# Input layer norm: how ScalarE and VectorE share the transposed PSUM banks when building the high and low parts of the activations

A Trainium2 kernel in raw Bass, reviewed for correctness before it was run.

## The reference

~~~python
import math
import jax, jax.numpy as jnp
from jax import lax
import numpy as np
D_MODEL = 1024
BATCH = 1
SEQ = 512
DEPTH = 1
DEC_BATCH = 8
DEC_SEQ = 4
PAST_LEN = 256
PAGE_SIZE = 128
HEAD_DIM = 64
H_A = 6
H_B = 6
C_GROUPS = 4
C_GROUP_DIM = 64
W_A = H_A * HEAD_DIM
W_B = H_B * HEAD_DIM
W_C = C_GROUPS * C_GROUP_DIM
MIX_WIDTH = W_A + W_B + W_C
IN_WIDTH = 3 * W_A + 3 * W_B + 2 * W_C
MOBA_BLOCK = 256
MOBA_TOPK = 3
MOBA_QBLOCK = 64
SB_QBLOCK = 128
CHUNK = 128
D_FF = 4 * D_MODEL
DEEPNORM_ALPHA = (2 * DEPTH) ** 0.25
DEEPNORM_BETA = (8 * DEPTH) ** -0.25
LN_EPS = 1e-5
kernel_name = 'hymba_moba_stickbreak_gmlp_deepnorm_step'
def layer_norm(x, g, b):
    xf = x.astype(jnp.float32)
    mu = xf.mean(-1, keepdims=True)
    var = jnp.square(xf - mu).mean(-1, keepdims=True)
    return ((xf - mu) * lax.rsqrt(var + LN_EPS) * g + b).astype(x.dtype)
def alibi_slopes(n):
    def pow2(m):
        start = 2.0 ** (-8.0 / m)
        return [start ** (i + 1) for i in range(m)]
    p = 2 ** int(math.floor(math.log2(n)))
    s = pow2(p)
    if p < n:
        s = s + pow2(2 * p)[0::2][: n - p]
    return jnp.asarray(np.array(s, dtype=np.float32))
def moba_attention(q, k, v, q_pos, slopes, q_block):
    Bn, H, Q, D = q.shape
    L = k.shape[2]
    n_blk = -(-L // MOBA_BLOCK)
    pad = n_blk * MOBA_BLOCK - L
    k = jnp.pad(k, ((0, 0), (0, 0), (0, pad), (0, 0)))
    v = jnp.pad(v, ((0, 0), (0, 0), (0, pad), (0, 0)))
    kb = k.reshape(Bn, H, n_blk, MOBA_BLOCK, D)
    vb = v.reshape(Bn, H, n_blk, MOBA_BLOCK, D)
    k_mean = kb.astype(jnp.float32).mean(3)
    k_sel = min(MOBA_TOPK, n_blk)
    scale = HEAD_DIM ** -0.5
    blk_ids = jnp.arange(n_blk)
    offs = jnp.arange(MOBA_BLOCK)
    bi = jnp.arange(Bn)[:, None, None]
    hi = jnp.arange(H)[None, :, None]
    def attend(args):
        qc, pc = args
        qb = pc.shape[0]
        cur = pc // MOBA_BLOCK
        gate = jnp.einsum('bhqd,bhnd->bhqn', qc.astype(jnp.float32), k_mean)
        gate = jnp.where(blk_ids[None, :] < cur[:, None], gate, -jnp.inf)
        _, top = lax.top_k(gate, k_sel)
        sel_ok = top < cur[:, None]
        cur_b = jnp.broadcast_to(cur[:, None], (Bn, H, qb, 1))
        blocks = jnp.concatenate([top, cur_b], -1)
        ok = jnp.concatenate([sel_ok, jnp.ones(cur_b.shape, bool)], -1)
        ns = blocks.shape[-1]
        flat = blocks.reshape(Bn, H, qb * ns)
        kg = kb[bi, hi, flat].reshape(Bn, H, qb, ns, MOBA_BLOCK, D)
        vg = vb[bi, hi, flat].reshape(Bn, H, qb, ns, MOBA_BLOCK, D)
        kpos = blocks[..., None] * MOBA_BLOCK + offs
        s = jnp.einsum('bhqd,bhqnsd->bhqns', qc, kg).astype(jnp.float32) * scale
        dist = (pc[:, None, None] - kpos).astype(jnp.float32)
        s = s - slopes[:, None, None, None] * dist
        mask = ok[..., None] & (kpos <= pc[:, None, None])
        s = jnp.where(mask, s, -jnp.inf)
        p = jax.nn.softmax(s.reshape(Bn, H, qb, ns * MOBA_BLOCK), axis=-1)
        p = p.reshape(Bn, H, qb, ns, MOBA_BLOCK).astype(v.dtype)
        return jnp.einsum('bhqns,bhqnsd->bhqd', p, vg)
    nq = Q // q_block
    qs = q.reshape(Bn, H, nq, q_block, D).transpose(2, 0, 1, 3, 4)
    ps = q_pos.reshape(nq, q_block)
    out = lax.map(attend, (qs, ps))
    return out.transpose(1, 2, 0, 3, 4).reshape(Bn, H, Q, D)
def stick_breaking_attention(q, k, v, q_pos, q_block):
    Bn, H, Q, D = q.shape
    L = k.shape[2]
    kpos = jnp.arange(L)
    scale = HEAD_DIM ** -0.5
    def attend(args):
        qc, pc = args
        z = jnp.einsum('bhqd,bhld->bhql', qc, k).astype(jnp.float32) * scale
        before = kpos[None, :] < pc[:, None]
        log_keep = jnp.where(before, jax.nn.log_sigmoid(-z), 0.0)
        after = lax.cumsum(log_keep, axis=3, reverse=True) - log_keep
        a = jnp.where(before, jnp.exp(jax.nn.log_sigmoid(z) + after), 0.0)
        return jnp.einsum('bhql,bhld->bhqd', a.astype(v.dtype), v)
    nq = Q // q_block
    qs = q.reshape(Bn, H, nq, q_block, D).transpose(2, 0, 1, 3, 4)
    ps = q_pos.reshape(nq, q_block)
    out = lax.map(attend, (qs, ps))
    return out.transpose(1, 2, 0, 3, 4).reshape(Bn, H, Q, D)
def chunk_spatial_gating(u, v, w_s, b_s):
    Bn, T, G, gd = v.shape
    n = min(T, CHUNK)
    w = jnp.tril(w_s[:, :n, :n])
    vc = v.reshape(Bn, T // n, n, G, gd)
    mix = jnp.einsum('gts,bcsgd->bctgd', w, vc) + jnp.transpose(b_s[:, :n])[:, :, None]
    return u * mix.reshape(Bn, T, G, gd)
def gather_pages(cache_l, page_table):
    g = cache_l[page_table]
    return g.reshape(g.shape[0], g.shape[1] * g.shape[2], g.shape[3], g.shape[4])
def hybrid_layer(h, past, q_pos, moba_qb, sb_qb, slopes, w_in, w_out, w_s, b_s,
                 lnc_g, lnc_b, ln1_g, ln1_b, w_ff1, w_ff2, ln2_g, ln2_b):
    Bn, T, _ = h.shape
    z = h @ w_in
    sizes = (W_A, W_A, W_A, W_B, W_B, W_B, W_C, W_C)
    splits = [sum(sizes[: i + 1]) for i in range(len(sizes) - 1)]
    qa, ka, va, qb, kb, vb, uc, vc = jnp.split(z, splits, axis=-1)
    qa = qa.reshape(Bn, T, H_A, HEAD_DIM)
    ka = ka.reshape(Bn, T, H_A, HEAD_DIM)
    va = va.reshape(Bn, T, H_A, HEAD_DIM)
    qb = qb.reshape(Bn, T, H_B, HEAD_DIM)
    kb = kb.reshape(Bn, T, H_B, HEAD_DIM)
    vb = vb.reshape(Bn, T, H_B, HEAD_DIM)
    if past is None:
        fka, fva, fkb, fvb = ka, va, kb, vb
    else:
        pka, pva, pkb, pvb = past
        fka = jnp.concatenate([pka, ka], axis=1)
        fva = jnp.concatenate([pva, va], axis=1)
        fkb = jnp.concatenate([pkb, kb], axis=1)
        fvb = jnp.concatenate([pvb, vb], axis=1)
    bhld = lambda t: t.transpose(0, 2, 1, 3)
    o_a = moba_attention(bhld(qa), bhld(fka), bhld(fva), q_pos, slopes, moba_qb)
    o_b = stick_breaking_attention(bhld(qb), bhld(fkb), bhld(fvb), q_pos, sb_qb)
    uc = jax.nn.gelu(uc).reshape(Bn, T, C_GROUPS, C_GROUP_DIM)
    vc = layer_norm(jax.nn.gelu(vc).reshape(Bn, T, C_GROUPS, C_GROUP_DIM), lnc_g, lnc_b)
    o_c = chunk_spatial_gating(uc, vc, w_s, b_s)
    mixed = jnp.concatenate([
        o_a.transpose(0, 2, 1, 3).reshape(Bn, T, W_A),
        o_b.transpose(0, 2, 1, 3).reshape(Bn, T, W_B),
        o_c.reshape(Bn, T, W_C)], axis=-1)
    h = layer_norm(DEEPNORM_ALPHA * h + mixed @ w_out, ln1_g, ln1_b)
    f = jnp.square(jax.nn.relu(h @ w_ff1)) @ w_ff2
    h = layer_norm(DEEPNORM_ALPHA * h + f, ln2_g, ln2_b)
    return h, (ka, va, kb, vb, vc.reshape(Bn, T, W_C))
def setup_inputs(seed: int = 0) -> dict:
    key = jax.random.key(seed)
    ks = jax.random.split(key, 24)
    n_pages = PAST_LEN // PAGE_SIZE
    n_used = DEC_BATCH * n_pages
    n_pool = n_used + n_used // 4
    f32 = jnp.float32
    nrm = lambda k, shape, s: jax.random.normal(k, shape, f32) * s
    cshape = (DEPTH, n_pool, PAGE_SIZE, H_A, HEAD_DIM)
    cshape_b = (DEPTH, n_pool, PAGE_SIZE, H_B, HEAD_DIM)
    page_table = jax.random.permutation(ks[6], n_pool)[:n_used].astype(jnp.int32).reshape(DEC_BATCH, n_pages)
    w_in = nrm(ks[7], (DEPTH, D_MODEL, IN_WIDTH), D_MODEL ** -0.5)
    col = jnp.arange(IN_WIDTH)
    is_value = ((col >= 2 * W_A) & (col < 3 * W_A)) | ((col >= 3 * W_A + 2 * W_B) & (col < 3 * W_A + 3 * W_B))
    w_in = w_in * jnp.where(is_value, DEEPNORM_BETA, 1.0).astype(f32)
    return {
        'x_prompt': nrm(ks[0], (BATCH, SEQ, D_MODEL), 1.0),
        'x_sample': nrm(ks[1], (DEC_BATCH, DEC_SEQ, D_MODEL), 1.0),
        'cache_k_a': nrm(ks[2], cshape, 1.0),
        'cache_v_a': nrm(ks[3], cshape, 1.0),
        'cache_k_b': nrm(ks[4], cshape_b, 1.0),
        'cache_v_b': nrm(ks[5], cshape_b, 1.0),
        'page_table': page_table,
        'ln_in_g': 1.0 + nrm(ks[8], (D_MODEL,), 0.02),
        'ln_in_b': nrm(ks[9], (D_MODEL,), 0.02),
        'w_in': w_in,
        'w_out': nrm(ks[10], (DEPTH, MIX_WIDTH, D_MODEL), MIX_WIDTH ** -0.5 * DEEPNORM_BETA),
        'w_spatial': nrm(ks[11], (DEPTH, C_GROUPS, CHUNK, CHUNK), CHUNK ** -0.5),
        'b_spatial': 1.0 + nrm(ks[12], (DEPTH, C_GROUPS, CHUNK), 0.1),
        'ln_c_g': 1.0 + nrm(ks[13], (DEPTH, C_GROUPS, C_GROUP_DIM), 0.02),
        'ln_c_b': nrm(ks[14], (DEPTH, C_GROUPS, C_GROUP_DIM), 0.02),
        'ln1_g': 1.0 + nrm(ks[15], (DEPTH, D_MODEL), 0.02),
        'ln1_b': nrm(ks[16], (DEPTH, D_MODEL), 0.02),
        'w_ff1': nrm(ks[17], (DEPTH, D_MODEL, D_FF), D_MODEL ** -0.5 * DEEPNORM_BETA),
        'w_ff2': nrm(ks[18], (DEPTH, D_FF, D_MODEL), D_FF ** -0.5 * DEEPNORM_BETA),
        'ln2_g': 1.0 + nrm(ks[19], (DEPTH, D_MODEL), 0.02),
        'ln2_b': nrm(ks[20], (DEPTH, D_MODEL), 0.02),
    }
def reference(x_prompt, x_sample, cache_k_a, cache_v_a, cache_k_b, cache_v_b, page_table,
              ln_in_g, ln_in_b, w_in, w_out, w_spatial, b_spatial, ln_c_g, ln_c_b,
              ln1_g, ln1_b, w_ff1, w_ff2, ln2_g, ln2_b):
    slopes = alibi_slopes(H_A)
    hp = layer_norm(x_prompt, ln_in_g, ln_in_b)
    hs = layer_norm(x_sample, ln_in_g, ln_in_b)
    pos_p = jnp.arange(SEQ, dtype=jnp.int32)
    pos_s = PAST_LEN + jnp.arange(DEC_SEQ, dtype=jnp.int32)
    st_p = []
    st_s = []
    for l in range(DEPTH):
        params = (w_in[l], w_out[l], w_spatial[l], b_spatial[l], ln_c_g[l], ln_c_b[l],
                  ln1_g[l], ln1_b[l], w_ff1[l], w_ff2[l], ln2_g[l], ln2_b[l])
        hp, sp = hybrid_layer(hp, None, pos_p, min(MOBA_QBLOCK, SEQ), min(SB_QBLOCK, SEQ), slopes, *params)
        past = (gather_pages(cache_k_a[l], page_table), gather_pages(cache_v_a[l], page_table),
                gather_pages(cache_k_b[l], page_table), gather_pages(cache_v_b[l], page_table))
        hs, ss = hybrid_layer(hs, past, pos_s, 1, DEC_SEQ, slopes, *params)
        st_p.append(sp)
        st_s.append(ss)
    k_a_prompt = jnp.stack([s[0] for s in st_p])
    v_a_prompt = jnp.stack([s[1] for s in st_p])
    k_b_prompt = jnp.stack([s[2] for s in st_p])
    v_b_prompt = jnp.stack([s[3] for s in st_p])
    k_a_sample = jnp.stack([s[0] for s in st_s])
    v_a_sample = jnp.stack([s[1] for s in st_s])
    k_b_sample = jnp.stack([s[2] for s in st_s])
    v_b_sample = jnp.stack([s[3] for s in st_s])
    v_c_sample = jnp.stack([s[4] for s in st_s])
    return (hp, hs, k_a_prompt, v_a_prompt, k_b_prompt, v_b_prompt,
            k_a_sample, v_a_sample, k_b_sample, v_b_sample, v_c_sample)
_drawn_inputs = setup_inputs
def setup_inputs(seed=0):
    import zlib
    import numpy as np
    out = dict(_drawn_inputs(seed))
    spreads = {}
    factors = {'b_spatial': 2.86,
     'ln_c_b': 2.917,
     'ln1_g': 7.824,
     'ln1_b': 7.8,
     'ln2_g': 8.055,
     'ln2_b': 8.361}
    for name, (base, spread) in spreads.items():
        noise = np.random.default_rng([zlib.crc32(name.encode()), seed]).standard_normal(out[name].shape)
        drawn = base * np.exp(spread * noise) if base else spread * noise
        out[name] = __import__('jax').numpy.asarray(drawn.astype(out[name].dtype))
    for name, factor in factors.items():
        out[name] = (out[name] * factor).astype(out[name].dtype)
    return out
~~~

## The kernel before

This version failed with a data race:

~~~text
PsumBankConflict: PSUM bank conflict (core 0): Activation READ(s_bank0) and the earlier DVE READ(s_bank0) both use PSUM bank 4, partitions 0-31, and nothing orders them: the earlier instruction is DVE instruction #19 and engine Activation is only synchronized with DVE instructions through #18. Two engines may not access one 2048-byte PSUM bank within the same 32-partition quadrant at the same time, reads included and whether or not their bytes overlap (here partitions 0-127 on DVE and 0-127 on Activation): the bank is one single-ported RAM per partition and the hardware does not arbitrate. On trn2 the NEFF runs to completion and NRT reports TRAINIUM_NC_ERROR_TYPE_PSUM_COLLISION (NRT_EXEC_COMPLETED_WITH_ERR, code 1004), a colliding read can return corrupted data and a colliding Activation or DVE write is mostly dropped; measured for every pairing of a PE write, an Activation read or write and a DVE read or write in one block, clean across quadrants and across banks. Order the two with a semaphore wait, or put them on different banks. (neuron-cc's scheduler fences such pairs, in a pass concourse does not run; Tile serializes the accesses to each PSUM bank.)
[cut]
~~~

Parts that the change does not touch are left out, as marked.

~~~python
from contextlib import ExitStack
import numpy as np
from concourse import mybir
ALU = mybir.AluOpType
ACT = mybir.ActivationFunctionType
AX_X = mybir.AxisListType.X
F32 = mybir.dt.float32
F32R = mybir.dt.float32r
I32 = mybir.dt.int32
P = 128
D_MODEL = 1024
KT = D_MODEL // P
SEQ = 512
NB = 8
NQ = 4
NS = NB * NQ
T = SEQ + NS
QT = SEQ // P
CUT = NS + 2 * P
WIDE = (T - CUT, CUT)
SAMPLES, PROMPT = slice(0, NS), slice(NS, T)
HD = 64
H = 6
PAIRS = H // 2
W_ATT = H * HD
GROUPS = 4
W_C = GROUPS * HD
PAST = 256
PAGE = 128
PAGES = PAST // PAGE
CHUNK = 128
D_FF = 4 * D_MODEL
SCALE = HD ** -0.5
ALPHA = 2 ** 0.25
EPS = 1e-5
MOBA_BLOCK = 256
MOBA_TOPK = 3
assert max(SEQ, PAST + NQ) <= 2 * MOBA_BLOCK and MOBA_TOPK >= 2
SLOPES = [0.25, 0.0625, 0.015625, 0.00390625, 0.5, 0.125]
NEG = -1e30
SK = PAST + NS
IN_UNITS = 22
OUT_UNITS = D_MODEL // P
FG = 4
NG = D_FF // (P * FG)
FF_UNITS = 2 * NG * FG
UNITS = IN_UNITS + OUT_UNITS + FF_UNITS
STAGE = 2
RING = 4
ITEMS = 2 * PAIRS * QT * 2
K_RING = 8
K_EARLY = 2
K_SLOT = (*range(8), 2, 3, 4, 5, 6, 7, 2, 3)
V_IN_KEYS = {(1, 2): 0, (1, 3): 1, (3, 0): 0, (3, 1): 1, (3, 2): 4, (3, 3): 5}
DVE_CENTRES = 4
X_ORDER = (QT, *range(QT))
C_TILE = (2, 3, 0, 1)
Y_ORDER = (0, 1, QT, 2, 3)
# ... lines 59 to 66 left out
CONST, CONSTS = _pack(("ident", P), ("below_neg", P), ("upto", P), ("mean", P))
S_CONST, S_CONSTS = _pack(("s_bias", 2 * SK), ("s_neg", 2 * SK), ("s_head", W_ATT),
                          ("s_pick", 16), ("s_chunk", NS))
S_ROWS = 4 * SK
def hybrid_layer(nc, x_prompt, x_sample, weights, cache_k_a, cache_v_a, cache_k_b, cache_v_b,
# ... lines 72 to 84 left out
    with ExitStack() as ctx:
        def sb(name, shape, dt=F32, to=None):
            return (to or ctx).enter_context(nc.sbuf_tensor(name, shape, dt))
        def sem(name):
            return ctx.enter_context(nc.semaphore(name))
        cst = sb("cst", [P, CONSTS])
        h_hi = sb("h_hi", [P, KT, T], F32R)
        h_lo = sb("h_lo", [P, KT, T], F32R)
        m_hi = sb("m_hi", [P, KT, T], F32R)
# ... lines 94 to 96 left out
        w_lo = sb("w_lo", [P, RING, KT * P], F32R)
        lnp = sb("lnp", [P, 4, KT])
        eps = sb("eps", [P, 1])
        warm = sb("warm", [P, 1])
# ... lines 101 to 114 left out
        xin = sb("xin", [P, QT + 1, D_MODEL], to=ph)
        x_n = sb("x_n", [P, KT, T], to=ph)
        dist = sb("dist", [P, SEQ], to=ph)
        x_st = sb("x_st", [P, QT + 1, 12], to=ph)
# ... lines 119 to 188 left out
        acc = ctx.enter_context(nc.psum_tensor("acc", [P, 4, 512], F32))
        s_bank = [ctx.enter_context(nc.psum_tensor(f"s_bank{j}", [P, 512], F32)) for j in range(2)]
        t_bank = ctx.enter_context(nc.psum_tensor("t_bank", [P, 512], F32))
        o_bank = ctx.enter_context(nc.psum_tensor("o_bank", [P, 512], F32))
# ... lines 193 to 208 left out
        x_norm, x_norm_dve = sem("x_norm"), sem("x_norm_dve")
        xt_ready = sem("xt_ready")
        xn_dve, xn_act = sem("xn_dve"), sem("xn_act")
        x_hi, x_lo = sem("x_hi"), sem("x_lo")
        w0_lo = sem("w0_lo")
        zeroed = sem("zeroed")
# ... lines 215 to 278 left out
        def x_step(q):
            hf, k = 1 - q // KT, q % KT
            bank = (s_bank[0], s_bank[1], t_bank, o_bank)[q % 4]
            return hf, k, bank[:, 0:WIDE[hf]], q % 4 == 3
        def first_bank(u, hf):
            return acc[:, 2 * (u % 2) + hf if u < 2 else hf, 0:WIDE[hf]]
# ... lines 285 to 289 left out
        OWN = (slice(0, HD), slice(HD, P))
        Q_PARTS = (slice(0, 2 * P), slice(2 * P, SEQ))
# ... lines 292 to 300 left out
        TURNS = [(0, 0), (0, 1), (1, 0), (1, 1), (2, 0), (2, 1), (3, 0), (4, 0), (3, 1), (4, 1)]
# ... lines 302 to 319 left out
        MLP_HEAD = [("up", 0), ("up", 1), ("down", 0)]
        MLP_BODY = [("up", 2), ("down", 1), ("up", 3), ("down", 2)]
        MLP_ROUNDS = (NG - 2) // 2
        MLP_TAIL = [("last", NG - 1)]
        UPS, DOWNS = FG, KT
# ... lines 325 to 329 left out
        OUT_ORDER = [(0, m) for m in range(RING)] + [(1, 0)] + [(0, m) for m in range(RING, KT)] \
            + [(1, m) for m in range(1, KT)]
        ACT0, DVE0 = act_reads(FF0), dve_reads(FF0)
        DVE_END = DVE0 + NG * (UPS + 2 * DOWNS)
# ... lines 334 to 348 left out
        def _(sp):
# ... lines 350 to 352 left out
            sp.dma_start(cst[:, at:at + n], consts[:, at:at + n]).then_inc(const_loaded, 16)
            sp.dma_start(lnp[:, :, :], ln_cols).then_inc(const_loaded, 16)
            for t in X_ORDER[2:]:
                sp.dma_start(x_rows_sb(t), x_rows[t]).then_inc(x_loaded[t], 16)
# ... lines 357 to 389 left out
                load_first(u)
            def load_values(gi, b4):
                for pg in range(PAGES):
                    y, grp = divmod(gi, 2)
                    sp.dma_start(values_of(gi, b4, pg),
                                 value_pages[y][pages[PAGES * (4 * grp + b4) + pg]]).then_inc(values_sem(gi, b4)[0], 16)
            sp.wait_ge(s_ready, ITEMS)
            sp.wait_ge(kv_turned, 3 * 2 * PAIRS)
            sp.wait_ge(z_copied, 2 * PAIRS)
            for n in range(4, K_RING):
                load_keys(n)
            load_values(0, 0)
            sp.wait_ge(p_scaled, ITEMS)
            sp.wait_ge(kv_out[0], 16 * 6)
            for b4 in range(1, 4):
                load_values(0, b4)
            sp.wait_ge(lo_done, IN_UNITS + RING)
            load_values(1, 0)
            load_values(1, 1)
            sp.wait_ge(s_scores_done, 1)
            load_values(1, 2)
            load_values(1, 3)
            for n in (8, 9):
                load_keys(n)
            sp.wait_ge(s_scores_done, 2)
            for n in (10, 11, 12, 13):
                load_keys(n)
            sp.wait_ge(s_values_done, 1)
            for b4 in range(4):
                load_values(2, b4)
            sp.wait_ge(s_scores_done, 3)
            for n in (14, 15):
                load_keys(n)
            load_values(3, 2)
            load_values(3, 3)
            sp.wait_ge(s_values_done, 2)
            load_values(3, 0)
            load_values(3, 1)
            for u in range(IN_UNITS + RING, FF0):
                load_first(u)
            def segment(kind, par, prev, c):
                for j in range(FG):
                    load_unit(c["unit"] + j, (FF0 + j) % STAGE, c["unit"] + (j - STAGE + 1))
            mlp(sp, segment)
            for j, row in enumerate((ln2_g, ln2_b)):
                sp.dma_start(ln2[:, j, :], row.to_broadcast([P, D_MODEL])).then_inc(ln2_loaded, 16)
            def store(o, j, done, count):
                t = Y_ORDER[o]
                dst = y_prompt[0, P * t:P * (t + 1), :] if t < QT else y_sample.rearrange("b t d -> (b t) d")
                sp.wait_ge(done, count)
                sp.dma_start(dst[:, 512 * j:512 * (j + 1)],
                             y_n[0:rows[t], o, 512 * j:512 * (j + 1)]).then_inc(y_written, 16)
            for n in range(5):
                store(n // 2, (1, 0)[n % 2], y_pool_done, n + 1)
            store(3, 0, y_dve_done, 1)
            store(3, 1, y_dve_done, 2)
            store(2, 0, y_pool_done, 6)
            store(4, 0, y_dve_done, 3)
            store(4, 1, y_dve_done, 4)
            sp.wait_ge(y_written, 16 * 2 * (QT + 1))
            for j in range(2):
                sp.wait_ge(kv_out[j], 16 * 6)
            sp.wait_ge(samples_written, 16 * 5)
        @block.gpsimd
        def _(pool):
            def lo_part(slot, stage, u):
                pool.wait_ge(hi_done, u + 1)
                for a in range(0, KT * P, 2 * P):
                    part = slice(a, a + 2 * P)
                    op = pool.tensor_tensor(w_lo[:, slot, part], w_raw[:, stage, part],
                                            w_hi[:, slot, part].bitcast(F32), ALU.subtract)
                op.then_inc(lo_done, 1)
            pool.memset(eps[:, :], EPS).then_inc(zeroed, 1)
            for y in range(2):
                pool.memset(qbd[y][:, :, :, :], 0.0).then_inc(zeroed, 1)
            pool.wait_ge(w_loaded[0], 16)
            pool.tensor_copy(w_hi[:, 0, :], w_raw[:, 0, :]).then_inc(hi_done, 1)
            pool.wait_ge(hi_done, 1)
            for a in range(4):
                part = slice(2 * P * a, 2 * P * (a + 1))
                pool.tensor_tensor(w_lo[:, 0, part], w_raw[:, 0, part], w_hi[:, 0, part].bitcast(F32),
                                   ALU.subtract).then_inc(w0_lo if a < 3 else lo_done, 1)
            lo_part(1, 1, 1)
            lo_part(2, 2 % STAGE, 2)
            pool.wait_ge(const2_loaded, 32)
            pool.tensor_copy(dist_r[:, :], dist[:, :]).then_inc(bias_ready, 1)
            for h in range(H):
                pool.tensor_scalar(sid_r[:, h, :], c_("ident"), SLOPES[h], None, ALU.mult).then_inc(bias_ready, 1)
            lo_part(3, 3 % STAGE, 3)
            pool.tensor_copy(id_r[:, :], c_("ident")).then_inc(bias_ready, 1)
            pool.tensor_copy(below_r[:, :], c_("below_neg")).then_inc(bias_ready, 1)
            def keep_samples(i):
                y, p = divmod(i, PAIRS)
                if i == 0:
                    pool.wait_ge(zeroed, 3)
                pool.wait_ge(acc_act, 3 * i + 3)
                pool.wait_ge(acc_dve, 3 * i + 3)
                for h in range(2):
                    r = slice(HD * h, HD * (h + 1))
                    pool.tensor_copy(qbd[y][r, :, p, 8 * p + NQ * h:8 * p + NQ * (h + 1)],
                                     z_q[i % 2][r, SAMPLES].rearrange("d (b q) -> d b q", q=NQ)).then_inc(q_copied, 1)
                    pool.wait_ge(q_copied, 2 * i + h + 1)
                pool.tensor_copy(k_new[y][:, p, :], z_kv[i % 2][:, 0, SAMPLES]).then_inc(z_copied, 1)
            for u in range(4, IN_UNITS + RING):
                lo_part(u % RING, u % STAGE, u)
                if u in (10, 12):
                    pool.wait_ge(s_const_loaded, 32)
                    a = 2 * ((u - 10) // 2)
                    src = c_("s_bias" if a == 0 else "s_neg")
                    pool.tensor_copy(sb_r[:, a:a + 2, :], src.rearrange("p (g k) -> p g k", k=SK)).then_inc(sb_ready, 1)
                if u >= 7 and (u - 7) % 3 == 0 and (u - 7) // 3 < 6:
                    pool.wait_ge(lo_done, u + 1)
                    keep_samples((u - 7) // 3)
            pool.wait_ge(m_ready, 6)
            pool.wait_ge(kv_out[0], 16 * 6)
            pool.wait_ge(kv_out[1], 16 * 6)
            for j, row in enumerate((lnc_g, lnc_b)):
                pool.dma_start(lnc[:, j, :], row.to_broadcast([P, W_C])).then_inc(g_loaded, 16)
            pool.dma_start(wsp[:, :, :], w_spatial).then_inc(g_loaded, 16)
            for g in range(GROUPS):
                j, g2 = divmod(g, 2)
                pool.dma_start(bsp[HD * g2:HD * (g2 + 1), j, :],
                               b_spatial[g:g + 1, :].to_broadcast([HD, CHUNK])).then_inc(g_loaded, 16)
            pool.wait_ge(wbd_zero, 1)
            for b in range(NB):
                pool.dma_start(wbd[NQ * b:NQ * (b + 1), :, NQ * b:NQ * (b + 1)],
                               w_spatial[0:NQ, :, 0:NQ]).then_inc(g_loaded, 16)
            pool.wait_ge(g_loaded, 16 * (3 + GROUPS + NB))
            for g in range(GROUPS):
                pool.tensor_tensor(wsp[:, g, :], wsp[:, g, :], c_("upto"), ALU.mult).then_inc(wsp_ready, 1)
                pool.tensor_tensor(wbd[:, g, :], wbd[:, g, :], c_("s_chunk", NS), ALU.mult).then_inc(wsp_ready, 1)
            for u in range(IN_UNITS + RING, FF0):
                pool.wait_ge(hi_done, u + 1)
                for a in range(0, KT * P, 2 * P):
                    part = slice(a, a + 2 * P)
                    op = pool.tensor_tensor(wo_lo[:, u - IN_UNITS - RING, part], w_raw[:, u % STAGE, part],
                                            wo_hi[:, u - IN_UNITS - RING, part].bitcast(F32), ALU.subtract)
                op.then_inc(lo_done, 1)
            for u in range(FF0, FF0 + RING):
                lo_part(u % RING, u % STAGE, u)
            pool.wait_ge(mean_copied, 2)
            for k in range(DVE_CENTRES, KT):
                pool.tensor_tensor(res[:, k, halves(1)], res[:, k, halves(1)], mean_b[:, halves(1)],
                                   ALU.subtract).then_inc(centred_pool, 1)
            pool.wait_ge(norm1_lo, 2 * KT)
            for k in range(KT):
                pool.tensor_scalar(res[:, k, :], res[:, k, :], lnp[:, 3, k:k + 1], ALPHA, ALU.add,
                                   ALU.mult).then_inc(res_scaled, 1)
            first = [True]
            def segment(kind, par, prev, c):
                if first[0]:
                    first[0] = False
                    return
                for j in range(FG):
                    lo_part((FF0 + j) % RING, (FF0 + j) % STAGE, c["unit"] + j)
            mlp(pool, segment)
            pool.wait_ge(ln2_loaded, 32)
            for n in range(6):
                o, j = n // 2, (1, 0)[n % 2]
                r, cols = rows[Y_ORDER[o]], slice(512 * j, 512 * (j + 1))
                y = y_n[0:r, o, cols]
                pool.wait_ge(y_copied, n + 1)
                pool.tensor_tensor(y, y, ln2[0:r, 0, cols], ALU.mult).then_inc(y_pool_scaled, 1)
                pool.wait_ge(y_pool_scaled, n + 1)
                pool.tensor_tensor(y, y, ln2[0:r, 1, cols], ALU.add).then_inc(y_pool_done, 1)
        @block.scalar
        def _(act):
            def hi_part(slot, stage, u, used, loaded):
                if used is not None:
                    act.wait_ge(half_done, used)
                act.wait_ge(w_loaded[stage], loaded)
                act.activation(w_hi[:, slot, :], w_raw[:, stage, :], ACT.Copy).then_inc(hi_done, 1)
            def hi_unit(u):
                hi_part(u % RING, u % STAGE, u, max(3, 2 * (u - RING + 1)), 16 * (u // STAGE + 1))
            act.wait_ge(zeroed, 1)
            act.activation(warm[:, :], eps[:, :], ACT.Sqrt)
            def x_std_step(o):
                t = X_ORDER[o]
                r = rows[t]
                act.wait_ge(x_stat, 3 * (o + 1))
                act.activation(x_sd[0:r, t:t + 1], x_mv[0:r, t, 1:2], ACT.Sqrt,
                               bias=eps[0:r, 0:1]).then_inc(x_std, 1)
            def x_normal(o, cols):
                t = X_ORDER[o]
                r = rows[t]
                act.wait_ge(x_factors, 2 * (o + 1))
                act.activation(xin[0:r, t, cols], xin[0:r, t, cols], ACT.Identity, bias=x_sh[0:r, t:t + 1],
                               scale=x_rs[0:r, t:t + 1]).then_inc(x_norm, 1)
            def x_high(q):
                hf, k, bank, own = x_step(q)
                act.wait_ge(xt_ready, q + 1)
                act.activation(h_hi[:, k, halves(hf)], bank, ACT.Identity, bias=lnp[:, 1, k:k + 1],
                               scale=lnp[:, 0, k:k + 1]).then_inc(x_hi, 1)
                if own:
                    act.activation(x_n[:, k, halves(hf)], bank, ACT.Identity, bias=lnp[:, 1, k:k + 1],
                                   scale=lnp[:, 0, k:k + 1]).then_inc(xn_act, 1)
            for o in range(2):
                x_std_step(o)
                x_normal(o, slice(0, D_MODEL))
            x_std_step(2)
            x_normal(2, slice(0, D_MODEL // 2))
            x_normal(2, slice(D_MODEL // 2, D_MODEL))
            x_std_step(3)
            act.wait_ge(const_loaded, 32)
            for q in range(2 * KT):
                x_high(q)
                if q == 1:
                    x_normal(3, slice(0, D_MODEL))
                if q in (3, 9, 13):
                    hi_part((1, 2, 3)[(3, 9, 13).index(q)], (1, 0, 1)[(3, 9, 13).index(q)],
                            (1, 2, 3)[(3, 9, 13).index(q)], None, (16, 32, 32)[(3, 9, 13).index(q)])
                if q == 4:
                    x_std_step(4)
            def read_half(u):
                i, j = divmod(u, 3)
                act.wait_ge(half_done, 2 * u + 1 if u >= 3 else (3, 4, 6)[u])
                src = acc[:, 0, 0:WIDE[0]] if u >= 3 else first_bank(u, 0)
                if u >= 18:
                    act.activation(z_c[:, C_TILE[u - 18], halves(0)], src, ACT.Copy).then_inc(acc_act, 1)
                    return
                if i >= 2 and j == 0:
                    act.wait_ge(z_copied, i - 1)
                    act.wait_ge(q_stack_lo, 8 * (i - 1))
                if i >= 2 and j == 1:
                    act.wait_ge(k_stack_lo, 2 * (i - 1))
                if j == 0:
                    act.activation(z_q[i % 2][:, halves(0)], src, ACT.Copy, scale=SCALE).then_inc(acc_act, 1)
                else:
                    act.activation(z_kv[i % 2][:, j - 1, halves(0)], src, ACT.Copy).then_inc(acc_act, 1)
            def stack_q_hi(i, part):
                cols = Q_PARTS[part]
                act.wait_ge(acc_act, 3 * i + 1)
                act.wait_ge(acc_dve, 3 * i + 1)
                if i:
                    act.wait_ge(s_ready, 8 * (i - 1) + 4 * (part + 1))
                for h in range(2):
                    src = z_q[i % 2][OWN[h], NS + cols.start:NS + cols.stop]
                    for order in range(2):
                        act.activation(q_st[OWN[h ^ order], h, order, cols], src, ACT.Copy).then_inc(q_stack_hi, 1)
            def stack_k_hi(i):
                act.wait_ge(acc_act, 3 * i + 2)
                act.wait_ge(acc_dve, 3 * i + 2)
                for h in range(2):
                    act.activation(k_st(i)[OWN[h], h, :], z_kv[i % 2][OWN[h], 0, PROMPT], ACT.Copy).then_inc(k_stack_hi, 1)
            for u in range(3):
                read_half(u)
                hi_unit(u + RING)
                if u == 0:
                    stack_q_hi(0, 0)
                elif u == 1:
                    stack_k_hi(0)
                else:
                    stack_q_hi(0, 1)
            def probs(n):
                i, s, t, h, L = item(n)
                b = n % 2
                if i < PAIRS:
                    act.wait_ge(max_ready, n + 1)
                else:
                    act.wait_ge(s_ready, n + 1)
                    act.wait_ge(p_scaled, n - 1)
                    act.activation(keep[:, b, 0:L], s_bank[b][:, 0:L], ACT.Sigmoid, scale=-1.0)
                if n >= 3:
                    act.wait_ge(pt_ready, n - 2)
                if i < PAIRS:
                    act.activation(prob[:, n % 3, 0:L], s_bank[b][:, 0:L], ACT.Exp, bias=nmx[:, b:b + 1],
                                   accum_out=rsum[:, b:b + 1]).then_inc(p_written, 1)
                else:
                    act.activation(prob[:, n % 3, 0:L], s_bank[b][:, 0:L], ACT.Sigmoid).then_inc(p_written, 1)
            def keep_turned(n):
                i, s, t, h, L = item(n)
                act.wait_ge(pt_ready, n + 1)
                act.activation(prob_t[h][:, t * (t + 1) // 2:(t + 1) * (t + 2) // 2, :],
                               pt_bank(n)[:, 0:L].rearrange("p (k q) -> p k q", q=P), ACT.Copy).then_inc(pt_read, 1)
            for n in range(ITEMS + 4):
                i, s = divmod(n, 8)
                if n < ITEMS:
                    probs(n)
                if n < ITEMS and s < 2:
                    act.wait_ge(kv_turned, 3 * i + s + 1)
                    if i >= 2:
                        act.wait_ge(kv_out[i % 2], 32 * (i // 2))
                    y, p = divmod(i, PAIRS)
                    dst = (k_tok, v_tok)[s][i % 2]
                    act.activation(dst[:, :, :], acc[:, 3, :], ACT.Copy).then_inc(kv_act, 1)
                    act.wait_ge(kv_act, 2 * i + s + 1)
                    act.dma_start(kv_prompt[y][s][:, :, P * p:P * (p + 1)], dst[:, :, :]).then_inc(kv_out[i % 2], 16)
                if 2 <= n < ITEMS + 2:
                    keep_turned(n - 2)
                if i >= 1 and s == 3:
                    act.wait_ge(o_ready, 4 * i)
                    act.activation(m_hi[:, i - 1, PROMPT], o_bank[:, :], ACT.Copy).then_inc(mhi_ready, 1)
                if n == ITEMS + 1:
                    act.wait_ge(acc_act, 20)
                    act.wait_ge(acc_dve, 20)
                    act.activation(z_c[:, 2:4, :], z_c[:, 2:4, :], ACT.Gelu_apprx_tanh).then_inc(gelu_done, 1)
                if n < ITEMS:
                    if i and s == 0:
                        stack_q_hi(i, 1)
                    if s in (1, 3, 6):
                        read_half(3 * (i + 1) + (1, 3, 6).index(s))
                    if s in (2, 5, 7):
                        u = 3 * (i + 1) + (2, 5, 7).index(s)
                        hi_unit(u + RING)
                    if i + 1 < 2 * PAIRS and s == 4:
                        stack_q_hi(i + 1, 0)
                    if i + 1 < 2 * PAIRS and s == 6:
                        stack_k_hi(i + 1)
            read_half(21)
            hi_unit(21 + RING)
            def s_softmax(g):
                if g:
                    act.wait_ge(s_probs_turned, g)
                if g < 2:
                    act.wait_ge(s_max_negated, g + 1)
                    act.activation(s_prob[:, :], t_bank[:, 0:SK], ACT.Exp, bias=s_stats[:, 4 * g + 1:4 * g + 2],
                                   accum_out=s_stats[:, 4 * g + 2:4 * g + 3]).then_inc(s_probs_written, 1)
                else:
                    act.wait_ge(s_scores_done, g + 1)
                    act.wait_ge(s_scaled, g)
                    act.activation(s_keep[:, :], t_bank[:, 0:SK], ACT.Sigmoid, scale=-1.0)
                    act.activation(s_prob[:, :], t_bank[:, 0:SK], ACT.Sigmoid).then_inc(s_probs_written, 1)
            act.wait_ge(m_ready, 6)
            act.wait_ge(vt_zero, 1)
            act.wait_ge(vt_ready, 1)
            for j in range(2):
                act.activation(vt[:, 2 * j:2 * j + 2, :], acc[:, j, :], ACT.Copy).then_inc(vt_read, 1)
            act.wait_ge(vt_ready, 2)
            act.activation(vt[0:NS, QT, :], acc[0:NS, 0, 0:W_C], ACT.Copy).then_inc(vt_read, 1)
            act.wait_ge(acc_act, IN_UNITS)
            act.wait_ge(acc_dve, IN_UNITS)
            act.activation(z_c[:, 0:2, :], z_c[:, 0:2, :], ACT.Gelu_apprx_tanh).then_inc(gelu_done, 1)
            s_softmax(0)
            act.wait_ge(v_steps, 3)
            act.activation(vsq[:, :, :], vt[:, :, :], ACT.Square).then_inc(v_sq, 1)
            act.wait_ge(v_steps, 4)
            act.activation(v_s[:, 2, :], v_s[:, 1, :], ACT.Sqrt, bias=eps[:, 0:1], scale=1.0 / HD).then_inc(v_sq, 1)
            for gi in range(1, 5):
                g = gi - 1
                y, grp = divmod(g, 2)
                act.wait_ge(s_probs_turned, g + 1)
                act.activation(s_pt[:, 0:2, :], o_bank[:, 0:2 * P], ACT.Copy).then_inc(s_probs_copied, 1)
                act.activation(s_pt[0:NS, 2, :], o_bank[0:NS, 2 * P:3 * P], ACT.Copy).then_inc(s_probs_copied, 1)
                if gi == 4:
                    act.wait_ge(v_steps, 8)
                    act.dma_start(v_c_sample.rearrange("l b t c -> (l b t) c"),
                                  vt[0:NS, QT, :]).then_inc(samples_written, 16)
                    act.wait_ge(kv_new_ready, 6)
                    for yy in range(2):
                        for w in range(2):
                            act.dma_start(kv_sample[yy][w], kv_new[yy][:, w, :]).then_inc(samples_written, 16)
                if g < 3:
                    s_softmax(g + 1)
                if g == 2:
                    act.wait_ge(mix_steps, 4)
                    act.activation(m_hi[:, 6:8, PROMPT], z_c[:, 0:2, PROMPT], ACT.Copy).then_inc(mix_hi, 1)
                act.wait_ge(s_picked, g + 1)
                act.activation(m_hi[:, 3 * y:3 * y + 3, 16 * grp:16 * (grp + 1)],
                               s_bank[1][:, 0:48].rearrange("p (t c) -> p t c", c=16), ACT.Copy).then_inc(s_hi_done, 1)
                if gi == 3:
                    act.wait_ge(mix_steps, 8)
                    act.activation(m_hi[:, 6:8, SAMPLES], z_c[:, 0:2, SAMPLES], ACT.Copy).then_inc(mix_hi, 1)
            act.wait_ge(s_lo_done, 4)
            act.wait_ge(mix_lo, 2)
            act.wait_ge(samples_written, 16 * 5)
            for u in range(IN_UNITS + RING, FF0):
                act.wait_ge(w_loaded[u % STAGE], 16 * (u // STAGE + 1))
                act.activation(wo_hi[:, u - IN_UNITS - RING, :], w_raw[:, u % STAGE, :], ACT.Copy).then_inc(hi_done, 1)
            def hi_ff(j):
                u = FF0 + j
                hi_part(u % RING, u % STAGE, u, 2 * IN_UNITS + OUT_ORDER.index((1, j)) + 1, 16 * (u // STAGE + 1))
            def relu_half(j, c):
                act.wait_ge(half_done, 2 * c["tile"] + j + 1)
                act.activation(relu[:, j, halves(0)], acc[:, 2 * (j % 2), 0:WIDE[0]], ACT.Relu).then_inc(acc_act, 1)
            def mean_copy(hf):
                act.wait_ge(mean_ready, hf + 1)
                act.activation(mean_b[:, halves(hf)], s_bank[hf][:, 0:WIDE[hf]], ACT.Copy).then_inc(mean_copied, 1)
            def squares(hf):
                for k in range(KT):
                    if hf and k >= DVE_CENTRES:
                        act.wait_ge(centred_pool, k - DVE_CENTRES + 1)
                    else:
                        act.wait_ge(centred, KT * hf + k + 1)
                    if hf:
                        act.wait_ge(sq_sums, KT - 1)
                    act.activation(sq[:, k, 0:WIDE[hf]], res[:, k, halves(hf)], ACT.Square).then_inc(sq_done, 1)
            def std(hf):
                act.wait_ge(var_ready, hf + 1)
                act.activation(sd_b[:, halves(hf)], (t_bank, o_bank)[hf][:, 0:WIDE[hf]], ACT.Sqrt,
                               bias=eps[:, 0:1]).then_inc(std_done, 1)
            def affine(hf):
                for k in range(KT):
                    act.wait_ge(scaled, KT * hf + k + 1)
                    act.activation(h_hi[:, k, halves(hf)], res[:, k, halves(hf)], ACT.Identity,
                                   bias=lnp[:, 3, k:k + 1]).then_inc(norm1_hi, 1)
            mean_copy(0)
            squares(0)
# ... lines 787 to 817 left out
            for o in range(QT + 1):
                r = rows[Y_ORDER[o]]
                act.wait_ge(y_aggregated, o + 1)
                act.activation(y_sd[0:r, o:o + 1], y_mv[0:r, o, 1:2], ACT.Sqrt, bias=eps[0:r, 0:1]).then_inc(y_std, 1)
                if o >= 3:
                    continue
                act.wait_ge(y_rec, 2 * (o + 1))
                for j in (1, 0):
                    act.activation(y_n[0:r, o, 512 * j:512 * (j + 1)], y_banks(o)[j][0:r, :], ACT.Identity,
                                   bias=y_sh[0:r, o:o + 1], scale=y_rs[0:r, o:o + 1]).then_inc(y_copied, 1)
        @block.vector
        def _(dve):
# ... lines 830 to 846 left out
            def x_value(q):
                hf, k, bank, other = x_step(q)
                if not other:
                    dve.wait_ge(xt_ready, q + 1)
                    dve.tensor_scalar(x_n[:, k, halves(hf)], bank, lnp[:, 0, k:k + 1], lnp[:, 1, k:k + 1],
                                      ALU.mult, ALU.add).then_inc(xn_dve, 1)
            def x_rest(q):
                hf, k, bank, other = x_step(q)
                dve.wait_ge(x_hi, q + 1)
                if other:
                    dve.wait_ge(xn_act, q // 4 + 1)
                else:
                    dve.wait_ge(xn_dve, q - q // 4 + 1)
                dve.tensor_tensor(h_lo[:, k, halves(hf)], x_n[:, k, halves(hf)],
                                  h_hi[:, k, halves(hf)].bitcast(F32), ALU.subtract).then_inc(x_lo, 1)
            for o in range(3):
                x_stats(o)
# ... lines 864 to 1061 left out
            def normed(hf, k):
                dve.scalar_tensor_tensor(res[:, k, halves(hf)], res[:, k, halves(hf)], lnp[:, 2, k:k + 1],
                                         rstd_b[:, halves(hf)], ALU.mult, ALU.mult).then_inc(scaled, 1)
            def h1_rest(hf, k):
                dve.wait_ge(norm1_hi, KT * hf + k + 1)
                dve.scalar_tensor_tensor(h_lo[:, k, halves(hf)], res[:, k, halves(hf)], lnp[:, 3, k:k + 1],
                                         h_hi[:, k, halves(hf)].bitcast(F32), ALU.add, ALU.subtract).then_inc(norm1_lo, 1)
            def res_part(hf):
                return lambda k: res[:, k, halves(hf)]
# ... lines 1071 to 1081 left out
            for q, (hf, m) in enumerate(OUT_ORDER):
                if hf == 0:
                    dve.tensor_tensor(res[:, m, :], h_hi[:, m, :].bitcast(F32), h_lo[:, m, :].bitcast(F32),
                                      ALU.add).then_inc(stream, 1)
                    dve.wait_ge(stream, m + 1)
# ... lines 1087 to 1228 left out
        def _(pe):
# ... lines 1230 to 1233 left out
            def turn_x(q, t):
                hf, k, bank, _ = x_step(q)
                at = 0 if t == QT else NS + P * t if t < 2 else P * (t - 2)
                mm = pe.transpose(bank[:, at:at + rows[t]], xin[0:rows[t], t, P * k:P * (k + 1)], ident(rows[t]))
                if t in (1, 3):
                    mm.then_inc(xt_ready, 1)
            pe.wait_ge(zeroed, 2)
            spin(4)
# ... lines 1242 to 1260 left out
            def in_unit(u, c):
# ... lines 1262 to 1267 left out
                hf = c // 4
                product(w_hi, w_lo, u % RING, cols, h_hi, h_lo, range(KT), acc[:, hf, 0:WIDE[hf]], hf,
                        slice(6 * (c % 4), 6 * (c % 4 + 1)))
            def first_unit(u, q):
                hf, k, _, _ = x_step(q)
                product(w_hi, w_lo, u, cols, h_hi, h_lo, range(KT), first_bank(u, hf), hf, slice(3 * k, 3 * k + 3))
            def turn_next(q):
                if q == 4:
# ... lines 1276 to 1387 left out
            def out_half(q, ks=range(KT)):
# ... lines 1389 to 1394 left out
                product(wh, wl, slot, cols, m_hi, m_lo, range(KT), out_bank(q), hf,
                        slice(3 * ks[0], 3 * (ks[-1] + 1)))
            def over_partitions(hf, bank, total, ready, done):
                pe.wait_ge(ready, (KT - 1) * (hf + 1))
                pe.matmul(bank[:, 0:WIDE[hf]], c_("mean"), total[:, halves(hf)], start=True, stop=True).then_inc(done, 1)
            def mean_step(hf):
                over_partitions(hf, s_bank[hf], r_sum, r_sums, mean_ready)
# ... lines 1402 to 1522 left out
            def up_half(j, hf, part=slice(None)):
                product(w_hi, w_lo, (FF0 + j) % RING, cols, h_hi, h_lo, range(KT),
                        acc[:, 2 * (j % 2) + hf, 0:WIDE[hf]], hf, part)
            def down_half(j, mj, par, out, hf):
# ... lines 1527 to 1663 left out
_OUTS = [("y_prompt", (1, SEQ, D_MODEL)), ("y_sample", (NB, NQ, D_MODEL)),
# ... lines 1665 to 1669 left out
def kernel(x_prompt, x_sample, cache_k_a, cache_v_a, cache_k_b, cache_v_b, page_table, ln_in_g,
# ... lines 1671 to 1692 left out
    for name, v in arrays.items():
        arrays[name] = v = np.ascontiguousarray(v)
        args.append(nc.dram_tensor(name, v.shape, mybir.dt.from_np(v.dtype), kind="ExternalInput").ap())
    for name, shape in _OUTS:
        args.append(nc.dram_tensor(name, shape, F32, kind="ExternalOutput").ap())
# ... lines 1698 to 1701 left out
~~~

## The change

Each transposed slice of the normalised input is now read out of its PSUM bank by one engine only. VectorE, or ScalarE on every fourth step, applies the gain and bias and writes the fp32 value to `x_n`. ScalarE then rounds that SBUF copy into `h_hi`, and VectorE forms `h_lo` as the difference. This removes the simultaneous bank reads by the two engines and keeps the existing split of work.

~~~diff
--- before.py
+++ after.py
@@ -576,14 +576,16 @@
                 act.activation(xin[0:r, t, cols], xin[0:r, t, cols], ACT.Identity, bias=x_sh[0:r, t:t + 1],
                                scale=x_rs[0:r, t:t + 1]).then_inc(x_norm, 1)
             def x_high(q):
                 hf, k, bank, own = x_step(q)
-                act.wait_ge(xt_ready, q + 1)
-                act.activation(h_hi[:, k, halves(hf)], bank, ACT.Identity, bias=lnp[:, 1, k:k + 1],
-                               scale=lnp[:, 0, k:k + 1]).then_inc(x_hi, 1)
                 if own:
+                    act.wait_ge(xt_ready, q + 1)
                     act.activation(x_n[:, k, halves(hf)], bank, ACT.Identity, bias=lnp[:, 1, k:k + 1],
                                    scale=lnp[:, 0, k:k + 1]).then_inc(xn_act, 1)
+                    act.wait_ge(xn_act, q // 4 + 1)
+                else:
+                    act.wait_ge(xn_dve, q - q // 4 + 1)
+                act.activation(h_hi[:, k, halves(hf)], x_n[:, k, halves(hf)], ACT.Copy).then_inc(x_hi, 1)
             for o in range(2):
                 x_std_step(o)
                 x_normal(o, slice(0, D_MODEL))
             x_std_step(2)
~~~

## The check

The check is the build for the chip, then a run in the instruction-level simulator with its race detector on. The run must end, and the outputs must be finite and agree with the reference within bounds. The ways it can end:

A. it passes
B. a data race: two accesses to the same memory (SBUF, PSUM or DRAM) that nothing orders, a PSUM bank conflict among them
C. a semaphore race: a wait that different increments can meet, or an increment or clear that is not ordered with a wait and can change what the wait sees
D. deadlock or hang: instructions wait on each other for ever, whether the build finds the cycle, the simulator stops, or the run times out
E. NaN or inf turns up in an output or on the way
F. wrong values: finite, but they differ from the reference by more than the check allows
G. a read of memory that was never written or still holds another tile's data, or an access out of bounds
H. the build refuses the kernel: no space, an operand or instruction that the hardware rules do not allow, or a check of the builder such as low-precision accumulation
I. the chip stops the program with an error

## The review, before the run

**Bank readers.** `x_step(q)` cycles through `s_bank[0]`, `s_bank[1]`, `t_bank`, `o_bank`.
- For q%4 in 0..2 the only remaining reader is `x_value` on VectorE, after `dve.wait_ge(xt_ready, q + 1)`.
- For q%4 == 3, `x_value` does nothing and ScalarE reads `o_bank` once, after its own `xt_ready` wait.
- The reported pair, two reads of `s_bank0`, is gone. The Trainium skill's "PSUM — Partial Sum Buffer" counts reads against reads as collisions, so single ownership is the right cure.

**Counts.**
- Non-own wait `xn_dve >= q - q//4 + 1`: q=0,1,2 give 1,2,3; q=4 gives 4; q=8 gives 7; q=14 gives 12. Each equals the number of non-own steps up to q, and only VectorE increments the semaphore.
- Own wait `xn_act >= q // 4 + 1`: q=3,7,11,15 give 1..4, one increment each. This is also the same-engine wait needed between writing `x_n` and reading it back.
- `x_hi` still rises once per q, in order, so `x_rest` keeps its meaning.

**Bank reuse by PE.** The wait before the next transpose is not shown. Whether it uses `x_hi`, `x_lo`, `xn_dve` or `xn_act`, each now implies that the sole bank read is complete. `x_hi` follows `x_n`, which follows the read. Dropping ScalarE's `xt_ready` wait on non-own steps is safe, because the order arrives through VectorE.

**`x_n` as a new ScalarE input.** Each (k, half) is written once, so there is no reuse inside the phase. Its memory belongs to `ph` and may be reused later. ScalarE's read ends before `x_hi`, and `x_rest` waits for that, so anything ordered after `x_rest` is also after the new read.

**Numerics.** `h_hi` is a Copy into F32R, as already done for `w_hi`. `h_lo` is `x_n - h_hi` from the same `x_n`. The sum is at least as consistent as before, when two engines computed the affine separately.

**Deadlock.** The new edge is `x_value(q)` before `x_high(q)`. A cycle needs VectorE to wait, in or ahead of `x_value(q)`, directly or through other engines, for ScalarE work at or after `x_high(q)`.
- `x_rest(q')` waits for its own `x_n`, so it follows `x_value(q')` and needs only `x_hi` up to q'.
- `x_std_step(3)` is issued before `x_high(0)`.
- `x_normal(3)`, after q=1, needs `x_factors` 8, whose input `x_std` 4 is already issued.
- `x_std_step(4)` follows `x_high(4)`, which now needs `x_value(4)`. If the hidden VectorE code put the last tile's factors before `x_value(4)`, the engines would lock. The old error helps a little: instruction #19 fits four `x_stats` (12) and three factor pairs (6) followed by `x_value(0)`. The last tile therefore comes later. A position after `x_value(4)` is likely but not visible.

**Semaphore sharing, unchanged.** `hi_done` gets its first increment from Pool and its second from ScalarE's `hi_part` at q=3, while Pool waits for 1. Nothing visible orders ScalarE's increment after that wait, and the earlier run stopped before reaching q=3. A strict checker could object.

**Other bank pairs.**
- Softmax reads follow `max_ready` or `s_max_negated`.
- `read_half` and `relu_half` use half-0 banks on ScalarE, apparently leaving half 1 to VectorE.
- The final normalisation waits for `y_rec`.
- No second simultaneous-read site shows, though much VectorE code is hidden.

**Least trusted place:** the hidden VectorE order around the last tile's statistics and factors against `x_value(4)`, then the shared `hi_done`.

Chances: A 0.63, B 0.12, C 0.09, D 0.08, E 0.01, F 0.04, G 0.01, H 0.01, I 0.01.

Forecast: A

## The result

The version failed with a semaphore race.

~~~text
SemaphoreRace: Activation (I-1128) increments semaphore 125:hi_done from 1 to 2 and is not ordered after Pool (I-614)'s wait for it >= 1, which can be met by Pool (I-612) (incremented it to 1) and also by this update: on hardware the wait may pass after either.
~~~

## The repair

A later version passed the same check. Against the failing version:

~~~diff
--- before.py
+++ after.py
@@ -204,19 +204,19 @@
         const_loaded, const2_loaded, s_const_loaded = sem("const_loaded"), sem("const2_loaded"), sem("s_const_loaded")
         pages_loaded = sem("pages_loaded")
         x_stat = sem("x_stat")
         x_std = sem("x_std")
         x_factors = sem("x_factors")
         x_norm, x_norm_dve = sem("x_norm"), sem("x_norm_dve")
         xt_ready = sem("xt_ready")
         xn_dve, xn_act = sem("xn_dve"), sem("xn_act")
         x_hi, x_lo = sem("x_hi"), sem("x_lo")
-        w0_lo = sem("w0_lo")
+        w0_hi, w0_lo = sem("w0_hi"), sem("w0_lo")
         zeroed = sem("zeroed")
         bias_ready, sb_ready = sem("bias_ready"), sem("sb_ready")
         w_loaded = [sem(f"w_loaded{j}") for j in range(STAGE)]
         hi_done, lo_done = sem("hi_done"), sem("lo_done")
         half_done = sem("half_done")
         acc_act, acc_dve = sem("acc_act"), sem("acc_dve")
         z_copied, q_copied = sem("z_copied"), sem("q_copied")
         q_stack_hi, q_stack_lo = sem("q_stack_hi"), sem("q_stack_lo")
         k_stack_hi, k_stack_lo = sem("k_stack_hi"), sem("k_stack_lo")
@@ -447,30 +447,30 @@
             store(4, 0, y_dve_done, 3)
             store(4, 1, y_dve_done, 4)
             sp.wait_ge(y_written, 16 * 2 * (QT + 1))
             for j in range(2):
                 sp.wait_ge(kv_out[j], 16 * 6)
             sp.wait_ge(samples_written, 16 * 5)
         @block.gpsimd
         def _(pool):
             def lo_part(slot, stage, u):
-                pool.wait_ge(hi_done, u + 1)
+                pool.wait_ge(hi_done, u)
                 for a in range(0, KT * P, 2 * P):
                     part = slice(a, a + 2 * P)
                     op = pool.tensor_tensor(w_lo[:, slot, part], w_raw[:, stage, part],
                                             w_hi[:, slot, part].bitcast(F32), ALU.subtract)
                 op.then_inc(lo_done, 1)
             pool.memset(eps[:, :], EPS).then_inc(zeroed, 1)
             for y in range(2):
                 pool.memset(qbd[y][:, :, :, :], 0.0).then_inc(zeroed, 1)
             pool.wait_ge(w_loaded[0], 16)
-            pool.tensor_copy(w_hi[:, 0, :], w_raw[:, 0, :]).then_inc(hi_done, 1)
-            pool.wait_ge(hi_done, 1)
+            pool.tensor_copy(w_hi[:, 0, :], w_raw[:, 0, :]).then_inc(w0_hi, 1)
+            pool.wait_ge(w0_hi, 1)
             for a in range(4):
                 part = slice(2 * P * a, 2 * P * (a + 1))
                 pool.tensor_tensor(w_lo[:, 0, part], w_raw[:, 0, part], w_hi[:, 0, part].bitcast(F32),
                                    ALU.subtract).then_inc(w0_lo if a < 3 else lo_done, 1)
             lo_part(1, 1, 1)
             lo_part(2, 2 % STAGE, 2)
             pool.wait_ge(const2_loaded, 32)
             pool.tensor_copy(dist_r[:, :], dist[:, :]).then_inc(bias_ready, 1)
             for h in range(H):
@@ -513,19 +513,19 @@
             pool.wait_ge(wbd_zero, 1)
             for b in range(NB):
                 pool.dma_start(wbd[NQ * b:NQ * (b + 1), :, NQ * b:NQ * (b + 1)],
                                w_spatial[0:NQ, :, 0:NQ]).then_inc(g_loaded, 16)
             pool.wait_ge(g_loaded, 16 * (3 + GROUPS + NB))
             for g in range(GROUPS):
                 pool.tensor_tensor(wsp[:, g, :], wsp[:, g, :], c_("upto"), ALU.mult).then_inc(wsp_ready, 1)
                 pool.tensor_tensor(wbd[:, g, :], wbd[:, g, :], c_("s_chunk", NS), ALU.mult).then_inc(wsp_ready, 1)
             for u in range(IN_UNITS + RING, FF0):
-                pool.wait_ge(hi_done, u + 1)
+                pool.wait_ge(hi_done, u)
                 for a in range(0, KT * P, 2 * P):
                     part = slice(a, a + 2 * P)
                     op = pool.tensor_tensor(wo_lo[:, u - IN_UNITS - RING, part], w_raw[:, u % STAGE, part],
                                             wo_hi[:, u - IN_UNITS - RING, part].bitcast(F32), ALU.subtract)
                 op.then_inc(lo_done, 1)
             for u in range(FF0, FF0 + RING):
                 lo_part(u % RING, u % STAGE, u)
             pool.wait_ge(mean_copied, 2)
             for k in range(DVE_CENTRES, KT):
~~~

## Which parts matter

Each of these was run through the same check:

- only the part of the repair at lines 213 to 213 (from `w0_lo = sem("w0_lo")`) of the failing version: failed with a semaphore race, as before
- only the part of the repair at lines 456 to 456 (from `pool.wait_ge(hi_done, u + 1)`) of the failing version: failed with a data race ("RaceCondition: Single-core race (core 0) / READ(w_raw) without proper synchronization with prior op WRITE(w_raw) that updates w_loaded1 to 16, but this READ only waited on w_loaded1 >= 0. The prior op is SDMA packets on HWDGE queue of SP (qSPDynamicHW) engines 0,1,2,3,4,5,6,7,8,9,10,11,12,13,14,15 (#8 on engine 0). / Prior Instruction I-60 :  SP DMACopy out=[dt.float32@w_raw_set+1024:[[2048, 128], [1, 1024]]] in=[dt.float32@weights_set+131072:[[1024, 128], [1, 1024]]] queue=qSPDynamicHW mode=Copy oob_is_err=True cce_op=AluOpType.bypass single_packet=Fals")
- only the part of the repair at lines 522 to 522 (from `pool.wait_ge(hi_done, u + 1)`) of the failing version: failed with a semaphore race, as before
- the repair without its part at lines 456 to 456 (from `pool.wait_ge(hi_done, u + 1)`) of the failing version: deadlocked ("DeadlockException: Deadlock detected! / simulate(): machine quiescent with 52 timeline(s) still parked — deadlock: /   core 0 I-1144: parked on SemWait { wait: SyncWait { sync_type: semaphore, id: 115, ant_name: Some("xn_dve"), wait_mode: sem_ge_imm, wait_value: Some(8), wait_reg: None }, receive_overhead_ns: 8 }")
- the repair without its part at lines 466 to 467 (from `pool.tensor_copy(w_hi[:, 0, :], w_raw[:, 0, :]).then_inc(hi_done, 1)`) of the failing version: failed with a data race ("RaceCondition: Single-core race (core 0) / READ(w_raw) without proper synchronization with prior op WRITE(w_raw) that updates w_loaded1 to 16, but this READ only waited on w_loaded1 >= 0. The prior op is SDMA packets on HWDGE queue of SP (qSPDynamicHW) engines 0,1,2,3,4,5,6,7,8,9,10,11,12,13,14,15 (#8 on engine 0). / Prior Instruction I-60 :  SP DMACopy out=[dt.float32@w_raw_set+1024:[[2048, 128], [1, 1024]]] in=[dt.float32@weights_set+131072:[[1024, 128], [1, 1024]]] queue=qSPDynamicHW mode=Copy oob_is_err=True cce_op=AluOpType.bypass single_packet=Fals")
- the repair without its part at lines 522 to 522 (from `pool.wait_ge(hi_done, u + 1)`) of the failing version: deadlocked ("DeadlockException: Deadlock detected! / simulate(): machine quiescent with 29 timeline(s) still parked — deadlock: /   core 0 I-1821: parked on SemWait { wait: SyncWait { sync_type: semaphore, id: 200, ant_name: Some("mean_ready"), wait_mode: sem_ge_imm, wait_value: Some(1), wait_reg: None }, receive_overhead_ns: 8 }")

## Why

**The fault.** `hi_done` is raised by two engines. Pool raises it once for weight unit 0 and then waits on it:

- `pool.tensor_copy(w_hi[:, 0, :], w_raw[:, 0, :]).then_inc(hi_done, 1)`
- `pool.wait_ge(hi_done, 1)`

ScalarE raises it for the later units, in `hi_part` and in its `wo_hi` loop. The first `hi_part` call is in the `x_high` loop at q=3, for unit 1, with `used` equal to None. The only wait inside that call is `act.wait_ge(w_loaded[stage], loaded)`, here `w_loaded[1]` at 16. ScalarE's earlier `act.wait_ge(zeroed, 1)` is met by Pool's first memset, which stands before the copy. No wait printed puts ScalarE's increment behind Pool's wait.

Pool's copy depends on `w_loaded[0]` and ScalarE's conversion on `w_loaded[1]`. So the wait for 1 can be met by either increment. In the run Pool's came first and ScalarE's took the count "from 1 to 2", which is what the message says.

**Not made by the change.** The diff touches only `x_high`. The `hi_done` lines were already there. The earlier version stopped at its PSUM bank conflict, and the new version got past that and met this race.

**What the repair does.** Pool's copy now raises `w0_hi`, and Pool waits on `w0_hi`. In the printed lines ScalarE alone is left on `hi_done`, in program order: units 1, 2, 3 in the `x_high` loop, units 4 to 25 by `hi_unit`, then the `wo_hi` units in order; the calls of `hi_ff` are not printed. After unit u the count is u, no longer u + 1. The waits in `lo_part` and in the `wo_lo` loop therefore drop to `u`. Each value now names one event, so this is a cure and not a silencing.

**What the part runs show.**

- The declaration alone, or the `wo_lo` wait alone, leaves the same race.
- Lowering the `lo_part` wait alone lets unit 1's wait for 1 be met by Pool's own copy. Pool then reads `w_raw` stage 1 without the `w_loaded[1]` order it used to get through ScalarE. That is the reported data race. Leaving out the new copy and wait lines gives the same race for the same reason.
- Leaving out the `lo_part` change deadlocks. Pool's `lo_part(1, 1, 1)` then needs `hi_done` at 2, which is ScalarE's unit 2 at q=9. That call stands after `x_high(9)`, whose wait is 9 - 2 + 1 = 8 on `xn_dve`. The parked wait is `xn_dve` at 8. VectorE's `x_rest(9)` waits for the same value, but only after `x_hi` at 10, which `x_high(9)` itself raises, so of the printed waits the parked one is that of `x_high(9)`. How the chain closes through PE is not settled.
- Leaving out the `wo_lo` change deadlocks later. At u = FF0 - 1 Pool needs FF0, but ScalarE has made FF0 - 1 increments when it leaves its `wo_hi` loop. The next ScalarE step printed is `mean_copy(0)`, which waits for `mean_ready` at 1, the parked value. `mean_ready` comes from PE. That PE in turn waits for Pool's last `wo_lo` part is the likely link, not one that is shown.

So the new copy and wait lines remove the race, both lowered waits keep the counts true, and the declaration only supplies the name. Dropping the declaration alone was not run. No part of the repair touches `x_high`.

## On a chip

Harm on a chip is not established: if ScalarE's increment came first, Pool's wait could pass before its own copy into `w_hi[:, 0, :]` had finished, as the tool message says of hardware. The Trainium skill's "GPSIMD Engine Reference" gives stale reads between consecutive Pool instructions for partitions that a different core wrote, while by the code the copy and the subtraction cover the same partitions, so each core would read its own.

## The review in hindsight

The review found the cause and chose another letter. It wrote "Nothing visible orders ScalarE's increment after that wait, and the earlier run stopped before reaching q=3. A strict checker could object." and then gave C only 0.09.

The step that went wrong was filing this under "Semaphore sharing, unchanged". Code outside the diff was treated as low risk, although the review itself noted that the earlier run had not reached it. Letter C describes an increment that is not ordered with a wait, which is what the review had just stated.

Following `hi_part(1, 1, 1, None, 16)` would have firmed it up: with `used` None it waits only for `w_loaded[1]`, and ScalarE's `zeroed` wait is met before Pool's copy. The suspicion was left open by every printed line, so A was not earned.

The review's counts for `xn_dve` and `xn_act` were right. Its main worry, a deadlock around `x_value(4)`, did not occur: the repaired version keeps the same `x_high` and passes.

## What to carry to other kernels

A fix for one failure can let the run reach code that no run has tested, so check the lines after the old stopping point as well as the diff. For each semaphore list every engine that increments it; where two do, check that no wait can be met by one engine's increment and also by the other's. When one engine's increments move to a semaphore of their own, every wait on the old one that counted them must shift with the count: here a missed shift gave a deadlock and lowering the `lo_part` wait without the move gave a data race.
